# A change to a kernel

A Trainium2 kernel in raw Bass for eight cores. Each change is traced through the code before it is run; then its result is given, and at the end why.

## The inputs

From the reference program:

~~~python
D_MODEL = 1024
BATCH = 1
SEQ = 2048
DEPTH = 2
CHUNK = 64
Q_BLOCK = 128
N_A_LAYERS = DEPTH // 2
N_B_LAYERS = DEPTH - N_A_LAYERS
A_HEADS = 8
A_NOPE = 128
A_ROPE = 64
A_VDIM = 128
A_QK = A_NOPE + A_ROPE
A_Q_LORA = 384
A_KV_LORA = 256
A_WIDTH = A_HEADS * A_VDIM
A_IN = A_Q_LORA + A_KV_LORA + A_ROPE + A_WIDTH
ROPE_THETA = 10000.0
B_Q_HEADS = 16
B_KV_HEADS = 2
B_GROUP = B_Q_HEADS // B_KV_HEADS
B_HEAD_DIM = 64
B_WIDTH = B_Q_HEADS * B_HEAD_DIM
B_KV_WIDTH = B_KV_HEADS * B_HEAD_DIM
WINDOW = 128
WIN_CHUNKS = WINDOW // CHUNK
NUM_BUCKETS = 32
MAX_DISTANCE = 128
DEEPNORM_ALPHA = (2 * DEPTH) ** 0.25
DEEPNORM_BETA = (8 * DEPTH) ** -0.25
NORM_EPS = 1e-5
MASK_VALUE = -1e30
kernel_name = "yoco_mla_swa_sink_deepnorm"
_drawn_inputs = setup_inputs
def setup_inputs(seed: int = 0) -> dict:
    key = jax.random.key(seed)
    ks = jax.random.split(key, 14)
    f32 = jnp.float32
    nrm = lambda k, shape, scale: jax.random.normal(k, shape, f32) * scale
    return {
        "x": nrm(ks[0], (BATCH, SEQ, D_MODEL), 1.0),
        "w_in_a": nrm(ks[1], (N_A_LAYERS, D_MODEL, A_IN), D_MODEL ** -0.5),
        "q_norm_a": 1.0 + nrm(ks[2], (N_A_LAYERS, A_Q_LORA), 0.02),
        "kv_norm_a": 1.0 + nrm(ks[3], (N_A_LAYERS, A_KV_LORA), 0.02),
        "w_uq_a": nrm(ks[4], (N_A_LAYERS, A_Q_LORA, A_HEADS * A_QK), A_Q_LORA ** -0.5),
        "w_ukv_a": nrm(ks[5], (N_A_LAYERS, A_KV_LORA, A_HEADS * (A_NOPE + A_VDIM)), A_KV_LORA ** -0.5),
        "w_o_a": nrm(ks[6], (N_A_LAYERS, A_WIDTH, D_MODEL), A_WIDTH ** -0.5 * DEEPNORM_BETA),
        "w_kv_shared": nrm(ks[7], (D_MODEL, 2 * B_KV_WIDTH), D_MODEL ** -0.5),
        "w_in_b": nrm(ks[8], (N_B_LAYERS, D_MODEL, 2 * B_WIDTH), D_MODEL ** -0.5),
        "sinks_b": nrm(ks[9], (N_B_LAYERS, B_Q_HEADS), 0.5),
        "w_o_b": nrm(ks[10], (N_B_LAYERS, B_WIDTH, D_MODEL), B_WIDTH ** -0.5 * DEEPNORM_BETA),
        "rel_bias_table": nrm(ks[11], (NUM_BUCKETS, B_Q_HEADS), 0.2),
        "ln_gain": 1.0 + nrm(ks[12], (DEPTH, D_MODEL), 0.02),
        "ln_bias": nrm(ks[13], (DEPTH, D_MODEL), 0.02),
    }
def setup_inputs(seed=0):
    import zlib
    import numpy as np
    out = dict(_drawn_inputs(seed))
    spreads = {}
    factors = {'w_in_a': 2.914,
     'q_norm_a': 8.0,
     'kv_norm_a': 8.0,
     'w_uq_a': 3.316,
     'w_ukv_a': 2.898,
     'w_o_a': 2.892,
     'sinks_b': 38.97,
     'rel_bias_table': 8.0}
    for name, (base, spread) in spreads.items():
        noise = np.random.default_rng([zlib.crc32(name.encode()), seed]).standard_normal(out[name].shape)
        drawn = base * np.exp(spread * noise) if base else spread * noise
        out[name] = __import__('jax').numpy.asarray(drawn.astype(out[name].dtype))
    for name, factor in factors.items():
        out[name] = (out[name] * factor).astype(out[name].dtype)
    return out
~~~

## The kernel

This version passes the check below. Parts that the changes do not touch are left out, as marked.

~~~python
import math
import numpy as np
import concourse.bass as bass
from concourse import mybir
F32 = mybir.dt.float32
F32R = mybir.dt.float32r
ALU = mybir.AluOpType
ACT = mybir.ActivationFunctionType
AX = mybir.AxisListType
P = 128
D = 1024
S = 2048
NCORES = 8
KD = D // P
CH = 512
NCH = S // CH
EPS = 1e-5
DEPTH = 2
ALPHA = (2 * DEPTH) ** 0.25
BIG = 2.0 ** 100
Q_LORA, KV_LORA, ROPE, NOPE, VD, HA = 384, 256, 64, 128, 128, 8
QT, KT = Q_LORA // P, KV_LORA // P
HALF = ROPE // 2
GATE0 = Q_LORA + KV_LORA + ROPE
SCALE = float(NOPE + ROPE) ** -0.5
OWN = S // NCORES
BLOCKS = OWN // P + 1
NQ = BLOCKS * P
FIRST = S // P - BLOCKS
Q0 = FIRST * P
KBS = S // P
CHUNK = 64
HB, BD, GROUPS, BUCKETS = 16, 64, 2, 32
BAND = 2 * P
LINE = 3 * P
PAIRS = HB // 2
LEAD = KD
XR = 12
OR = 5
NOWN = QT + KD
WARM = 10
WR = 9
NW = 4 * KD
def r(ap):
    return ap.bitcast(F32)
def need(eng, sem, count):
    if count > 0:
        eng.wait_ge(sem, count)
def product(nc, out, wh, wl, ah, al, first, last):
    nc.tensor.matmul(out, wh, ah, start=first, stop=False)
    nc.tensor.matmul(out, wh, al, start=False, stop=False)
    return nc.tensor.matmul(out, wl, ah, start=False, stop=last)
def attention_steps():
# ... lines 54 to 56 left out
    def q_units(h):
        return [[("QR", h // 2)]] * (h % 2 == 0) + [[("QN", h)]]
    def pv_units(h):
        groups = [[("T", h, 2)]] + [[("T", h, kt), ("PV", h, kt - 3)] for kt in range(3, KBS)]
        return groups + [[("PV", h, KBS - 3)], [("PV", h, KBS - 2)], [("PV", h, KBS - 1), ("O", h)]]
    def behind(h, i, work):
        softmax = [("E", h, i, kb) for kb in range(NCH)] + [("N", h, i)]
        steps = []
        for kb in range(NCH):
            steps.append(("S", h, i, kb))
            if i == 0 and h > 0 and kb >= 2:
                steps.append(("T", h - 1, kb - 2))
        steps.append(("M", h, i))
        every = 2 if len(work) >= 2 * len(softmax) else 1
        for n in range(max(len(work), len(softmax))):
            last = softmax[n // every:n // every + 1] if (n + 1) % every == 0 else []
            unit = work[n] if n < len(work) else []
            steps += last + unit if last and last[0][0] == "N" else unit + last
        return steps
    steps = sum(q_units(0) + k_units(0)[:3] + rotated(0) + k_units(0)[3:] + v_units(0, 0, 2), [])
    for h in range(HA):
        even = h % 2 == 0 and h > 0
        first = pv_units(h - 1)[:-3] if h else v_units(0, 2, 5)
        second = pv_units(h - 1)[-3:] if h else v_units(0, 5, 8)
# ... lines 81 to 89 left out
def build(nc, x_t, x_rows_in, w_kv_a, w_own, gains, key_turn_in, key_table_in, key_mask_in, query_mask_in, w_u, w_up, w_ring, w_kv,
          ln_gain, ln_bias, sinks, rel_table, onehot, swa_key_mask_in, swa_query_mask_in, ident_in, out):
    BASE = -(-nc.sbuf_base // 1024) * 1024
    KB = 1024
    def at(name, where, shape, dt=F32):
        return nc.alloc_sbuf_tensor_at(name, shape, dt, offset=BASE + int(where * KB))
# ... lines 96 to 102 left out
    PT = 4
# ... lines 104 to 111 left out
    UW, PW = (QT + KT) * P, KT * 2 * VD + QT * P
# ... lines 113 to 127 left out
    OWN_AT = [(96, 108), (100, 112), (104, 116), (64, 88), (68, 92)]
# ... lines 129 to 131 left out
    LAT = KT * P
# ... lines 133 to 177 left out
    bank = [nc.alloc_psum_tensor(f"bank{i}", [P, CH], F32) for i in range(8)]
    line = nc.dram_tensor("bias_line", [HB, P, LINE], F32).ap()
    sem = lambda name: nc.alloc_semaphore(name)
    sems = lambda name, n: [sem(f"{name}{i}") for i in range(n)]
    WP = KD
# ... lines 183 to 187 left out
    mask_in, mask_done, key_mask_done = sem("mask_in"), sem("mask_done"), sem("key_mask_done")
    kv_read, sq_done, sq_split, ssq_done = sem("kv_read"), sem("sq_done"), sem("sq_split"), sem("ssq_done")
    sq_added, sq_hi_done = sem("sq_added"), sem("sq_hi_done")
    SQ_PLACE = (2, 0, 1)
# ... lines 192 to 199 left out
    STEPS = attention_steps()
    WORK = [st for st in STEPS if st[0] in ("T", "K", "QN", "QR", "V")]
    UNIT = {u: n for n, u in enumerate(WORK)}
    HIGH = {u: n for n, u in enumerate([u for u in WORK if u[0] != "QR"])}
# ... lines 204 to 207 left out
    LATE_BLOCK = HA * BLOCKS - 2
    def prob_of(b, c0, c1):
        return prob_late[b - LATE_BLOCK][:, c0:c1] if b >= LATE_BLOCK else prob[:, b % 4, c0:c1]
# ... lines 211 to 219 left out
    def w_ready(eng, m):
        eng.wait_ge(w_split, m + 1)
    HIGH_FILL = [("w", 1, 0), ("w", 1, 1), ("w", 2, 0), ("w", 2, 1), ("g", 0), ("w", 3, 0), ("w", 3, 1), ("g", 1), ("w", 4, 0),
                 ("w", 4, 1), ("g", 2), ("g", 3), ("g", 4), ("g", 5)]
    LOW_FILL = [(), (), ("w", 1, 0), ("w", 1, 1), ("w", 2, 0), ("w", 2, 1), ("g", 0), ("w", 3, 0), ("w", 3, 1), ("g", 1),
                ("w", 4, 0), ("w", 4, 1), ("g", 2), ("g", 3), ("g", 4), ("g", 5)]
    EARLY = 5
    LATE = range(PAIRS - 3, PAIRS)
# ... lines 228 to 246 left out
    ORDER = (1, 2, 0)
    last_exp = score_no(HA - 1, BLOCKS - 1, NCH - 1) + 1
    all_pv = HA * KBS
    with nc.Block() as block:
        @block.sync
        def _(sp):
            def load_x(j):
                need(sp, x_used, j - XR + 1)
                sp.dma_start(x_raw[:, j % XR, :], x_t[j]).then_inc(x_loaded[j % XR], 16)
            def load_own(o):
                need(sp, own_done, o - OR + 1)
                if 3 <= o < OR:
                    sp.wait_ge(x_used, 3 * KD)
                sp.dma_start(own_raw[o % OR][:, :, :], w_own[o]).then_inc(own_loaded[o % OR], 16)
# ... lines 261 to 264 left out
            def load_table(c):
                sp.dma_start(key_turn[:, c, :], key_turn_in[:, c * CH:(c + 1) * CH]).then_inc(table_in, 16)
# ... lines 267 to 269 left out
            for j in range(XR, NCH * KD):
                load_x(j)
                if j >= XR + 2 and j % 2 == 0 and (j - XR - 2) // 2 < NCH:
                    load_table((j - XR - 2) // 2)
                if j >= 2 * KD and j % 4 == 3 and (j - 2 * KD) // 4 < 3:
                    load_own((j - 2 * KD) // 4)
                if j == 2 * KD + 6:
# ... lines 277 to 294 left out
            def load_w(m):
                before = m - WR
                if KD <= before:
                    sp.wait_ge(tile_done, before - KD + 1)
                elif before == KD - 1:
                    sp.wait_ge(half_done, 2 * BLOCKS)
                elif before >= 0:
                    sp.wait_ge(w_used, before + 1)
                sp.dma_start(w_raw[slot(m)][:, :], w_ring[m]).then_inc(w_loaded[slot(m)], 16)
            for h in range(HA - 1):
# ... lines 305 to 308 left out
                if h == 5:
                    sp.wait_ge(line_copied, 1)
                    sp.dma_start(line, line_sb[:, :].unsqueeze(1).broadcast_to(list(line.shape))).then_inc(line_stored, 16)
                if h % 2 == 0 and h + 2 < HA:
                    sp.wait_ge(work_done, UNIT["V", h // 2, 7] + 1)
                    sp.dma_start(up_raw[:, :], w_up[h // 2 + 1]).then_inc(up_loaded, 16)
# ... lines 315 to 332 left out
            def load_bias(n):
                need(sp, swa_max, 4 * (n - 1))
                sp.dma_start(bias[:, n % 2, :, :], bands[:, 2 * n:2 * n + 2, :]).then_inc(bias_in[n % 2], 16)
# ... lines 336 to 353 left out
        def _(pool):
            pool.memset(r(ones[:, :]), 1.0).then_inc(consts_set, 1)
            pool.memset(eps[:, :], EPS).then_inc(consts_set, 1)
            for part in (last_hi, last_lo):
                pool.memset(r(part[:, 0:P]), 0.0).then_inc(consts_set, 1)
            def rotate_key(c):
                both, whole = rot_k[:, c % 2, :], rot_k[0:ROPE, c % 2, :]
                pool.wait_ge(rms_done, c + 1)
                pool.wait_ge(rk_swapped, 2 * c + 2)
                pool.wait_ge(table_in, 16 * NCH)
                pool.tensor_tensor(both, both, key_turn[:, c, :], ALU.mult).then_inc(rk_parts, 1)
                pool.wait_ge(rk_parts, c + 1)
                pool.wait_ge(rk_moved, c + 1)
                pool.tensor_tensor(whole, whole, rot_moved[:, :], ALU.add).then_inc(rk_sum, 1)
            def key_low(c):
                keys = slice(c * CH, (c + 1) * CH)
                pool.wait_ge(rk_sum, c + 1)
                pool.wait_ge(rk_hi, 2 * c + 2)
                pool.tensor_tensor(kr[ROPE:, keys], rot_k[0:ROPE, c % 2, :], r(kr[0:ROPE, keys]), ALU.subtract).then_inc(kr_split, 1)
            for c in range(NCH):
                rotate_key(c)
                key_low(c)
                pool.wait_ge(kr_split, c + 1)
            def split_u(h):
                pool.wait_ge(u_loaded, 16 * (h + 1))
                pool.tensor_copy(u_hi[:, :], u_raw[:, :]).then_inc(u_hi_done, 1)
                pool.wait_ge(u_hi_done, h + 1)
                pool.tensor_tensor(u_lo[:, :], u_raw[:, :], r(u_hi[:, :]), ALU.subtract).then_inc(u_split, 1)
            def split_up(p):
                pool.wait_ge(up_loaded, 16 * (p + 1))
                pool.tensor_copy(up_hi[:, :], up_raw[:, :]).then_inc(up_hi_done, 1)
                pool.wait_ge(up_hi_done, p + 1)
                pool.tensor_tensor(up_lo[:, :], up_raw[:, :], r(up_hi[:, :]), ALU.subtract).then_inc(up_split, 1)
            def normalise(h, i):
                b = block_no(h, i)
                pool.wait_ge(rinv_done, b + 1)
                for kb in range(NCH):
                    tile = prob_of(b, kb * CH, kb * CH + width(i, kb))
                    pool.tensor_scalar(tile, tile, rinv[:, b % 2:b % 2 + 1], 1.0, ALU.mult, ALU.mult).then_inc(norm_done, 1)
            def rotate_queries(p):
                raw, rotated, swapped = (rot_q[:, n, :] for n in range(3))
                cos, sin = query_table[:, 0, :], query_table[:, 1, :]
                pool.wait_ge(work_free, UNIT["QR", p] + 1)
                if p == 0:
                    pool.wait_ge(consts_in, 48)
                need(pool, norm_done, NCH * block_no(2 * p - 1, 1))
                pool.wait_ge(up_split, p + 1)
                for n in range(4):
                    to, from_ = (slice(x * HALF, (x + 1) * HALF) for x in (n, n ^ 1))
                    pool.tensor_tensor(swapped[to], raw[from_], sin[from_], ALU.mult).then_inc(rq_parts, 1)
                    pool.wait_ge(rq_parts, 5 * p + n + 1)
                pool.tensor_tensor(rotated, raw, cos, ALU.mult).then_inc(rq_parts, 1)
                pool.wait_ge(rq_parts, 5 * p + 5)
                pool.tensor_tensor(rotated, rotated, swapped, ALU.add).then_inc(rq_sum, 1)
                pool.wait_ge(rq_sum, p + 1)
            split_u(0)
            split_up(0)
            rotate_queries(0)
            for h in range(HA):
                if h + 1 < HA:
                    split_u(h + 1)
                for i in range(BLOCKS):
                    normalise(h, i)
                    if i == 0 and h % 2 == 1 and h + 1 < HA:
                        rotate_queries((h + 1) // 2)
                if h % 2 == 0 and h + 2 < HA:
                    split_up(h // 2 + 1)
            def swa_normalise(n):
                pool.wait_ge(swa_rinv, n + 1)
                for u in range(4):
                    tile = prob_b[:, n % 2, u, :]
                    pool.tensor_scalar(tile, tile, rinvb[:, n % 2, u:u + 1], 1.0, ALU.mult, ALU.mult).then_inc(swa_norm, 1)
            def gated_split(n):
                pool.wait_ge(swa_gated, 2 * n + 2)
                pool.tensor_copy(gb_hi[:, n, :], gate_b[:, n, :]).then_inc(gb_hi_done, 1)
                pool.wait_ge(gb_hi_done, n + 1)
                pool.tensor_tensor(gb_lo[:, n, :], gate_b[:, n, :], r(gb_hi[:, n, :]), ALU.subtract).then_inc(gb_split, 1)
            for n in range(PAIRS):
                if n >= 4:
                    gated_split(n - 4)
                swa_normalise(n)
            gated_split(PAIRS - 4)
            pool.wait_ge(affine_b_in, 32)
            pool.wait_ge(rstd_done, BLOCKS + 1)
            pool.wait_ge(centred, BLOCKS + 1)
            y = y_rows[:, 1, :]
            pool.tensor_scalar(y, y, rstd[:, BLOCKS % 2, 1:2], 1.0, ALU.mult, ALU.mult).then_inc(pool_row_scaled, 1)
            pool.wait_ge(pool_row_scaled, 1)
            pool.tensor_tensor(y, y, affine_b[:, 1, :], ALU.add).then_inc(pool_row_done, 1)
        @block.tensor
        def _(pe):
            def sum_squares(g):
                pe.wait_ge(sq_split, g + 1)
                if 0 < g < NCH:
                    pe.wait_ge(rms_done, g)
                o, n = bank[6 if g < NCH else 7][:, 0:sq_width(g)], sq_width(g)
                nc.tensor.matmul(o, ones[:, :], sq_hi[:, 0:n], start=True, stop=False)
                nc.tensor.matmul(o, ones[:, :], sq_lo[:, 0:n], start=False, stop=True).then_inc(ssq_done, 1)
            pe.wait_ge(consts_set, 2)
            for n in range(WARM):
                nc.tensor.matmul(bank[7][:, :].rearrange("p (a n) -> p a n", a=4), ones[:, :],
                                 ones[:, :].unsqueeze(1).broadcast_to([P, 4, P]), start=True, stop=True)
            for c in range(NCH):
                need(pe, kv_read, c - 1)
                need(pe, c_done, (c - 1) * KT)
                for k in range(KD):
                    j = c * KD + k
                    pe.wait_ge(wkv_split, 2 * k + 2)
# ... lines 462 to 469 left out
                    last.then_inc(x_used, 1)
                    if k == 3 and c > 0:
                        sum_squares(c - 1)
            own0 = Q0 - (NCH - 1) * CH
# ... lines 474 to 495 left out
            def claim(unit):
                need(pe, work_free, UNIT[unit] - 2)
                return work_bank(unit)
# ... lines 499 to 501 left out
            for st in STEPS:
# ... lines 503 to 543 left out
                elif st[0] == "S":
                    _, h, i, kb = st
                    if i == 0 and kb == 0:
                        pe.wait_ge(rq_split, h + 1)
                        pe.wait_ge(work_free, UNIT["QN", h] + 1)
                    if h == 0 and i == 0:
                        pe.wait_ge(kr_split, kb + 1)
                        if kb == 0:
# ... lines 552 to 595 left out
            def turn_rows(seq, t):
                pe.wait_ge(row_done, seq + 1)
                for b in range(2):
                    need(pe, x_turn_split, 2 * seq + b - 1)
                    for j in range(4):
                        k = b * 4 + j
                        last = nc.tensor.transpose(bank[4 + b][:, j * P:(j + 1) * P], y_rows[:, t, k * P:(k + 1) * P], ident[:, :])
                    last.then_inc(x_turned, 1)
            rows = lambda t: slice(t * P, (t + 1) * P)
            for seq, t in enumerate(ORDER):
# ... lines 606 to 609 left out
                for k in range(KD):
# ... lines 611 to 613 left out
                    for n in range(2):
# ... lines 615 to 617 left out
                        if k == KD - 1:
                            last.then_inc(half_done, 1)
                    if seq == BLOCKS - 1 and k < KD - 1:
                        last.then_inc(w_used, 1)
                    if seq == BLOCKS - 1 and k == 5:
                        turn_rows(1, ORDER[1])
                if seq == 1:
# ... lines 625 to 641 left out
            def keys_and_values():
                pe.wait_ge(x_turn_split, 6)
                pe.wait_ge(kvw_split, 1)
                for j, out_ in ((1, bank[7]), (0, bank[6])):
                    for k in range(KD):
                        last = product(nc, out_[:, 0:NQ], kvw_hi[:, j, k, :], kvw_lo[:, j, k, :], xt_hi[:, k, :], xt_lo[:, k, :],
                                       k == 0, k == KD - 1)
                    last.then_inc(kv_done, 1)
            def turn_values():
                pe.wait_ge(v_copied, 1)
                for j in range(BLOCKS):
                    last = nc.tensor.transpose(bank[7][:, j * P:(j + 1) * P], v_turn[:, j * P:(j + 1) * P], ident[:, :])
                last.then_inc(v_turned, 1)
# ... lines 655 to 676 left out
            TILES = [(0, 0, 0), (0, 0, 1), (1, 0, 0), (1, 0, 1), (1, 1, 0), (1, 1, 1), (2, 1, 0), (2, 1, 1)]
            def swa_turn(n):
                pe.wait_ge(swa_norm, 4 * n + 4)
                for b in range(2):
                    need(pe, swa_turn_split, 2 * (n - 1) + b + 1)
                    if n == 0:
                        pe.wait_ge(x_turn_split, 6)
                    for j in range(4):
                        key, row, a = TILES[4 * b + j]
                        at_ = (key - row) * P
                        last = nc.tensor.transpose(bank[4 + b][:, j * P:(j + 1) * P], prob_b[:, n % 2, 2 * a + row, at_:at_ + P],
                                                   ident[:, :])
                    last.then_inc(swa_turned, 1)
            def swa_values(n):
# ... lines 691 to 697 left out
                for key, t0, t1, o0 in ((1, 2, 6, 0), (0, 0, 2, 0), (2, 6, 8, 2 * P)):
                    hi, lo = (x[:, n % 2, t0:t1, :].rearrange("p a n -> p (a n)") for x in (ptb_hi, ptb_lo))
                    o = out_[:, o0:o0 + (t1 - t0) * P]
                    for x, (a, b) in enumerate(((vs_hi, hi), (vs_hi, lo), (vs_lo, hi))):
                        last = nc.tensor.matmul(o, a[:, key, kv, :], b, start=key == 1 and x == 0, stop=key == 2 and x == 2,
                                                skip_group_check=True)
                last.then_inc(swa_pv, 1)
            def output_b(t, n, k0, k1):
                for k in range(k0, k1):
                    m = 3 * KD + k
                    w_ready(pe, m)
                    pe.wait_ge(gb_split, k + 1)
                    cols = slice(n * CH, (n + 1) * CH)
                    last = product(nc, bank[2 * (1 - t) + n][:, :], gb_hi[:, k, rows(t)], gb_lo[:, k, rows(t)],
                                   w_hi[slot(m)][:, cols], w_lo[slot(m)][:, cols], k == 0, k == KD - 1)
                if k1 == KD:
                    last.then_inc(half_done, 1)
# ... lines 715 to 750 left out
        def _(act):
            copy = lambda out_, in_: nc.scalar.activation(out_, in_, ACT.Copy)
            def x_high(j):
                act.wait_ge(x_loaded[j % XR], 16 * (j // XR + 1))
                copy(x_hi[:, j % XR, :], x_raw[:, j % XR, :]).then_inc(x_hi_done, 1)
            def square(place, src, width_):
                nc.scalar.activation(sq[:, place, 0:width_], src, ACT.Square).then_inc(sq_done, 1)
            def square_high(g):
                act.wait_ge(sq_added, sq_adds(g + 1))
                need(act, ssq_done, g)
                copy(sq_hi[:, 0:sq_width(g)], sq[:, 0, 0:sq_width(g)]).then_inc(sq_hi_done, 1)
            def kv_squares(c):
                act.wait_ge(x_used, (c + 1) * KD)
                need(act, sq_split, c)
                for n in range(KT):
                    square(n, bank[3 * (c % 2) + n][:, :], CH)
                need(act, kv_read, c)
                copy(rot_low[:, :], bank[3 * (c % 2) + KT][ROPE:, :]).then_inc(rk_low, 1)
            def key_swap(c):
                act.wait_ge(kv_read, c + 1)
                for n in range(2):
                    to = slice(ROPE + n * HALF, ROPE + (n + 1) * HALF)
                    copy(rot_k[to, c % 2, :], rot_k[(1 - n) * HALF:(2 - n) * HALF, c % 2, :]).then_inc(rk_swapped, 1)
            def key_move(c):
                act.wait_ge(rk_parts, c + 1)
                need(act, rk_sum, c)
                copy(rot_moved[:, :], rot_k[ROPE:, c % 2, :]).then_inc(rk_moved, 1)
            def key_high(c):
                keys = slice(c * CH, (c + 1) * CH)
                act.wait_ge(rk_sum, c + 1)
                copy(kr[0:ROPE, keys], rot_k[0:ROPE, c % 2, :]).then_inc(rk_hi, 1)
                copy(krm[0:ROPE, keys], rot_k[0:ROPE, c % 2, :]).then_inc(rk_hi, 1)
            def kv_rms(c):
                act.wait_ge(ssq_done, c + 1)
                need(act, c_done, c * KT)
                if c == 0:
                    act.wait_ge(consts_set, 2)
                nc.scalar.activation(rms[:, :], bank[6][:, :], ACT.Sqrt, bias=eps[:, 0:1], scale=1.0 / KV_LORA).then_inc(rms_done, 1)
            def kv_high(c):
                keys = slice(c * CH, (c + 1) * CH)
                act.wait_ge(c_done, (c + 1) * KT)
                copy(ckv_hi[:, :, keys], c_norm[:, :, :]).then_inc(c_hi, 1)
            def wkv_high(p):
                k = slice(p, p + 1)
                act.wait_ge(wkv_loaded[p], 16)
                copy(wkv_hi[:, k, :], wkv_raw[:, k, 0:LAT]).then_inc(wkv_hi_done, 1)
                copy(w_rope[:, k, 0:ROPE], wkv_raw[:, k, LAT:]).then_inc(wkv_hi_done, 1)
            def own_high(o):
                act.wait_ge(own_loaded[o % OR], 16 * (o // OR + 1))
                copy(own_hi[o % OR][:, :, :], own_raw[o % OR][:, :, :]).then_inc(own_hi_done, 1)
            nc.scalar.preload_act_table_set("sqrt_and_others")
            for p in range(WP):
                wkv_high(p)
                x_high(p)
            for j in range(NCH * KD):
                c, k = j // KD, j % KD
                if c > 0 and k == 0:
                    kv_squares(c - 1)
                if c > 0 and k == 1:
                    square_high(c - 1)
                    if c > 1:
                        key_move(c - 2)
                if c > 0 and k == 3:
                    kv_rms(c - 1)
                if j + LEAD < NCH * KD:
                    x_high(j + LEAD)
                elif j % 2 == 0:
                    own_high((j + LEAD - NCH * KD) // 2)
                if c > 0 and k == 1:
                    key_swap(c - 1)
                if c > 1 and k == 2:
                    kv_high(c - 2)
                if c > 1 and k == 3:
                    key_high(c - 2)
            kv_squares(NCH - 1)
            def q_squares(t):
                act.wait_ge(own_done, t + 1)
                if t > 0:
                    act.wait_ge(sq_split, NCH)
                square(SQ_PLACE[t], bank[t][:, 0:NQ], NQ)
            square_high(NCH - 1)
            key_move(NCH - 2)
            key_swap(NCH - 1)
            kv_high(NCH - 2)
            key_high(NCH - 2)
            own_high(4)
            q_squares(0)
            kv_rms(NCH - 1)
            key_move(NCH - 1)
            own_high(5)
            q_squares(1)
            kv_high(NCH - 1)
            key_high(NCH - 1)
            own_high(6)
            act.wait_ge(mask_in, 32)
            for s in range(4):
                copy(qr_lm[ROPE:, s, :], query_mask[ROPE:, :]).then_inc(mask_done, 1)
            q_squares(2)
            square_high(NCH)
            own_high(7)
            act.wait_ge(ssq_done, NCH + 1)
            nc.scalar.activation(rms_q[:, :], bank[7][:, 0:NQ], ACT.Sqrt, bias=eps[:, 0:1], scale=1.0 / Q_LORA).then_inc(rms_q_done, 1)
            nc.scalar.preload_act_table_set("silu_and_others")
            own_high(8)
            for g in range(KD):
                o = QT + g
                act.wait_ge(own_done, o + 1)
                nc.scalar.activation(gate[:, g, :], own_bank(o)[:, 0:NQ], ACT.Silu).then_inc(gate_done, 1)
                if g == 1:
                    act.wait_ge(kr_split, NCH)
                    act.wait_ge(cq_done, QT)
                    copy(cq_hi[:, :, :], cq_raw[:, :, :]).then_inc(cq_hi_done, 1)
                if g in (1, 2):
                    own_high(8 + g)
                if g == 3:
                    copy(krm[ROPE:, :], mask_raw[ROPE:, :]).then_inc(key_mask_done, 1)
            nc.scalar.preload_act_table_set("exp_and_others")
            def w_high(m):
                act.wait_ge(w_loaded[slot(m)], 16 * (m // WR + 1))
                copy(w_hi[slot(m)][:, :], w_raw[slot(m)][:, :]).then_inc(w_hi_done, 1)
            def w_high_half(m, half):
                act.wait_ge(w_loaded[slot(m)], 16 * (m // WR + 1))
                if m > 0:
                    act.wait_ge(score_done, last_exp)
                cols = slice(half * CH, (half + 1) * CH)
                last = copy(w_hi[slot(m)][:, cols], w_raw[slot(m)][:, cols])
                if half == 1:
                    last.then_inc(w_hi_done, 1)
            def gated_head_high(h):
                act.wait_ge(gated_done, h + 1)
                act.wait_ge(score_done, last_exp)
                copy(g_hi[:, h, :], gate[:, h, :]).then_inc(g_hi_done, 1)
            for st in STEPS:
                if st in HIGH:
                    n = UNIT[st]
                    act.wait_ge(work_done, n + 1)
                    b = work_bank(st)
                    if st[0] == "K":
                        copy(k_hi[:, st[2] * CH:(st[2] + 1) * CH], b[:, :]).then_inc(work_hi, 1)
                    elif st[0] == "QN":
                        copy(q_hi[:, st[1] % 2, :], b[:, 0:NQ]).then_inc(work_hi, 1)
                    elif st[0] == "V":
                        dst = v_hi[:, 2 * st[2]:2 * st[2] + 2, :].rearrange("p a n -> p (a n)")
                        copy(dst, b[:, :]).then_inc(work_hi, 1)
                    else:
                        _, h, kt = st
                        i0 = max(0, kt - FIRST)
                        dst = last_hi[:, P:] if i0 == BLOCKS - 1 else pt_hi[kt % PT][:, i0 * P:]
                        copy(dst, b[:, i0 * P:NQ]).then_inc(work_hi, 1)
                elif st[0] == "RH":
                    h = st[1]
# ... lines 902 to 914 left out
                if st in (("V", 2, 6), ("V", 2, 7)):
                    w_high_half(0, st[2] - 6)
                if st[0] == "PV" and st[1] == HA - 1 and st[2] < len(HIGH_FILL):
                    what, *of = HIGH_FILL[st[2]]
                    if what == "w":
# ... lines 920 to 931 left out
            def root(row):
                act.wait_ge(mean_done, row + 1)
                nc.scalar.activation(rstd[:, row % 2, 0:1], mv[:, 1:2], ACT.Sqrt, bias=eps[:, 0:1], scale=1.0).then_inc(std_done, 1)
            def turn_high(seq, t):
                for b in range(2):
                    act.wait_ge(x_turned, 2 * seq + b + 1)
                    copy(xt_hi[:, b * 4:(b + 1) * 4, t * P:(t + 1) * P],
                         bank[4 + b][:, :].rearrange("p (a n) -> p a n", a=4)).then_inc(x_turn_hi, 1)
# ... lines 940 to 950 left out
            def gate_tile(n):
                act.wait_ge(tile_done, n + 1)
                nc.scalar.activation(gate_b[:, n, :], tile_bank(n)[:, 0:OWN], ACT.Silu).then_inc(gate_b_done, 1)
            GATE_TURNS = [(12, 13), (14, 15), (16, 17), (18,), (19,), (20,), (21,), (22,)]
# ... lines 955 to 985 left out
            def query_high(n):
                act.wait_ge(tile_done, KD + n + 1)
                if n == 0:
                    act.wait_ge(half_added, 2 * BLOCKS)
                need(act, swa_scored, 4 * (n - 1))
                for a in range(2):
                    src = bank[2 + n % 2][a * BD:(a + 1) * BD, 0:OWN]
                    for twice in range(2):
                        nc.scalar.activation(qb_hh[twice * BD:(twice + 1) * BD, n % 2, a, :], src, ACT.Copy, scale=BD ** -0.5)\
                            .then_inc(qb_hi_done, 1)
            def swa_softmax(n):
                act.wait_ge(swa_neg, n + 1)
                for u in range(4):
                    p = prob_b[:, n % 2, u, :]
                    nc.scalar.activation(p, p, ACT.Exp, bias=nmaxb[:, n % 2, u:u + 1], scale=1.0,
                                         accum_out=sumb[:, n % 2, u:u + 1]).then_inc(swa_exp, 1)
                for a in range(2):
                    nc.scalar.activation(esink[:, n % 2, 2 * a:2 * a + 2], nmaxb[:, n % 2, 2 * a:2 * a + 2], ACT.Exp,
                                         bias=sink[:, 2 * n + a:2 * n + a + 1], scale=1.0).then_inc(swa_sink, 1)
            def swa_turn_high(n):
                for b in range(2):
                    act.wait_ge(swa_turned, 2 * n + b + 1)
                    need(act, swa_pv, n - 1)
                    copy(ptb_hi[:, n % 2, 4 * b:4 * b + 4, :].rearrange("p a n -> p (a n)"), bank[4 + b][:, :]).then_inc(swa_turn_hi, 1)
            def gated_high(n):
                act.wait_ge(swa_gated, 2 * n + 2)
                act.wait_ge(gb_split, n)
                copy(gb_hi[:, n, :], gate_b[:, n, :]).then_inc(gb_hi_done, 1)
            TURNS = {3: 23, 4: 24, 5: 25, 6: 26, 7: 27, 8: 28, 9: 29, 10: 30, 11: 31}
# ... lines 1015 to 1030 left out
        @block.vector
        def _(dve):
            tt = nc.vector.tensor_tensor
            def low(dst, src, hi):
                return tt(dst, src, r(hi), ALU.subtract)
            def wkv_low(p):
                k = slice(p, p + 1)
                dve.wait_ge(wkv_hi_done, 2 * p + 2)
                low(w_rope[:, k, ROPE:], wkv_raw[:, k, LAT:], w_rope[:, k, 0:ROPE]).then_inc(wkv_split, 1)
                low(wkv_lo[:, k, 0:LAT], wkv_raw[:, k, 0:LAT], wkv_hi[:, k, :]).then_inc(wkv_split, 1)
            def x_low(j):
                dve.wait_ge(x_hi_done, j + 1)
                low(x_lo[:, j % XR, :], x_raw[:, j % XR, :], x_hi[:, j % XR, :]).then_inc(x_split, 1)
            def own_low(o):
                dve.wait_ge(own_hi_done, o + 1)
                low(own_lo[o % OR][:, :, :], own_raw[o % OR][:, :, :], own_hi[o % OR][:, :, :]).then_inc(own_split, 1)
            def add_squares(g, count):
                for n in range(1, count):
                    a = sq[:, 0, 0:sq_width(g)]
                    need(dve, sq_added, sq_adds(g) + n - 1)
                    tt(a, a, sq[:, n, 0:sq_width(g)], ALU.add).then_inc(sq_added, 1)
            def square_low(g):
                dve.wait_ge(sq_hi_done, g + 1)
                n = sq_width(g)
                low(sq_lo[:, 0:n], sq[:, 0, 0:n], sq_hi[:, 0:n]).then_inc(sq_split, 1)
            def kv_read_out(c):
                dve.wait_ge(sq_done, (c + 1) * KT)
                add_squares(c, KT)
                dve.wait_ge(rk_low, c + 1)
                need(dve, kr_split, c - 1)
                tt(rot_k[0:ROPE, c % 2, :], bank[3 * (c % 2) + KT][0:ROPE, :], rot_low[:, :], ALU.add).then_inc(kv_read, 1)
            def kv_norm(c):
                if c == 0:
                    dve.wait_ge(gain_in, 16)
                need(dve, ckv_split, c)
                dve.wait_ge(rms_done, c + 1)
                nc.vector.reciprocal(rms[:, :], rms[:, :]).then_inc(rinv_k, 1)
                dve.wait_ge(rinv_k, c + 1)
                for n in range(KT):
                    nc.vector.scalar_tensor_tensor(out=c_norm[:, n, :], in0=bank[3 * (c % 2) + n][:, :], scalar=gain[:, n:n + 1],
                                                   in1=rms[:, :], op0=ALU.mult, op1=ALU.mult).then_inc(c_done, 1)
            def kv_low(c):
                keys = slice(c * CH, (c + 1) * CH)
                dve.wait_ge(c_hi, c + 1)
                low(ckv_lo[:, :, keys], c_norm[:, :, :], ckv_hi[:, :, keys]).then_inc(ckv_split, 1)
            for p in range(WP):
                wkv_low(p)
                x_low(p)
            for j in range(NCH * KD):
                c, k = j // KD, j % KD
                if c > 0 and k == 0:
                    kv_read_out(c - 1)
                if c > 0 and k == 1:
                    square_low(c - 1)
                if j + LEAD < NCH * KD:
                    x_low(j + LEAD)
                elif j % 2 == 0:
                    own_low((j + LEAD - NCH * KD) // 2)
                if c > 1 and k == 2:
                    kv_low(c - 2)
                if c > 0 and k == 3:
                    kv_norm(c - 1)
            kv_read_out(NCH - 1)
            def q_read_out(t):
                dve.wait_ge(sq_done, NCH * KT + t + 1)
                nc.vector.tensor_copy(cq_raw[:, t, :], bank[t][:, 0:NQ]).then_inc(own_read, 1)
            square_low(NCH - 1)
            kv_low(NCH - 2)
            own_low(4)
            q_read_out(0)
            kv_norm(NCH - 1)
            own_low(5)
            q_read_out(1)
            kv_low(NCH - 1)
            own_low(6)
            q_read_out(2)
            add_squares(NCH, QT)
            square_low(NCH)
            own_low(7)
            dve.wait_ge(rms_q_done, 1)
            nc.vector.reciprocal(rms_q[:, :], rms_q[:, :]).then_inc(rinv_k, 1)
            dve.wait_ge(rinv_k, NCH + 1)
            dve.wait_ge(own_read, QT)
            for t in range(QT):
                nc.vector.scalar_tensor_tensor(out=cq_raw[:, t, :], in0=cq_raw[:, t, :], scalar=gain[:, KT + t:KT + t + 1],
                                               in1=rms_q[:, :], op0=ALU.mult, op1=ALU.mult).then_inc(cq_done, 1)
            own_low(8)
            dve.wait_ge(cq_hi_done, 1)
            low(cq_lo[:, :, :], cq_raw[:, :, :], cq_hi[:, :, :]).then_inc(cq_split, 1)
            own_low(9)
            own_low(10)
            def w_low(m):
                dve.wait_ge(w_hi_done, m + 1)
                low(w_lo[slot(m)][:, :], w_raw[slot(m)][:, :], w_hi[slot(m)][:, :]).then_inc(w_split, 1)
            def w_low_half(m, half):
                dve.wait_ge(w_hi_done, m + 1)
                cols = slice(half * CH, (half + 1) * CH)
                last = low(w_lo[slot(m)][:, cols], w_raw[slot(m)][:, cols], w_hi[slot(m)][:, cols])
                if half == 1:
                    last.then_inc(w_split, 1)
            def gated_head_low(h):
                dve.wait_ge(g_hi_done, h + 1)
                low(g_lo[:, h, :], gate[:, h, :], g_hi[:, h, :]).then_inc(g_split, 1)
            for st in STEPS:
                if st in HIGH:
                    b = work_bank(st)
                    dve.wait_ge(work_hi, HIGH[st] + 1)
                    if st[0] == "K":
                        keys = slice(st[2] * CH, (st[2] + 1) * CH)
                        low(k_lo[:, keys], b[:, :], k_hi[:, keys]).then_inc(work_free, 1)
                    elif st[0] == "QN":
                        low(q_lo[:, st[1] % 2, :], b[:, 0:NQ], q_hi[:, st[1] % 2, :]).then_inc(work_free, 1)
                    elif st[0] == "V":
                        hi, lo = (x[:, 2 * st[2]:2 * st[2] + 2, :].rearrange("p a n -> p (a n)") for x in (v_hi, v_lo))
                        low(lo, b[:, :], hi).then_inc(work_free, 1)
                    else:
                        _, h, kt = st
                        i0, s = max(0, kt - FIRST), kt % PT
                        hi, lo = (last_hi[:, P:], last_lo[:, P:]) if i0 == BLOCKS - 1 else (pt_hi[s][:, i0 * P:], pt_lo[s][:, i0 * P:])
                        low(lo, b[:, i0 * P:NQ], hi).then_inc(work_free, 1)
                elif st[0] == "QR":
                    pair, b = st[1], work_bank(st)
                    dve.wait_ge(work_done, UNIT[st] + 1)
                    need(dve, rq_split, 2 * pair)
                    nc.vector.tensor_copy(rot_q[:, 0, :], b[:, 0:NQ]).then_inc(work_free, 1)
                elif st[0] == "RL":
                    h = st[1]
                    dve.wait_ge(rq_hi, 2 * h + 2)
                    part = slice(h % 2 * ROPE, (h % 2 + 1) * ROPE)
                    low(qr_lm[0:ROPE, h % 4, :], rot_q[part, 1, :], qr_hh[part, h % 4, :]).then_inc(rq_split, 1)
                elif st[0] == "S":
# ... lines 1162 to 1184 left out
                if st in (("V", 3, 6), ("V", 3, 7)):
                    w_low_half(0, st[2] - 6)
                if st[0] == "PV" and st[1] == HA - 1 and st[2] < len(LOW_FILL) and LOW_FILL[st[2]]:
                    what, *of = LOW_FILL[st[2]]
                    if what == "w":
# ... lines 1190 to 1196 left out
            def add_half(row, t, x, bank0, n):
                y, cols = y_rows[:, t, :], slice(n * CH, (n + 1) * CH)
                dve.wait_ge(half_done, 2 * row + n + 1)
                nc.vector.scalar_tensor_tensor(out=y[:, cols], in0=x[:, cols], scalar=ALPHA, in1=bank[bank0 + n][:, :],
                                               op0=ALU.mult, op1=ALU.add).then_inc(half_added, 1)
                dve.wait_ge(half_added, 2 * row + n + 1)
                nc.vector.bn_stats(stats[:, n, :], y[:, cols]).then_inc(stat_done, 1)
            def centre(row, t, affine):
                y = y_rows[:, t, :]
                dve.wait_ge(stat_done, 2 * row + 2)
                nc.vector.bn_aggr(mv[:, :], stats[:, :, :]).then_inc(mean_done, 1)
                dve.wait_ge(mean_done, row + 1)
                nc.vector.scalar_tensor_tensor(out=y, in0=y, scalar=mv[:, 0:1], in1=affine[:, 0, :], op0=ALU.subtract,
                                               op1=ALU.mult).then_inc(centred, 1)
            def inverse(row):
                dve.wait_ge(std_done, row + 1)
                nc.vector.reciprocal(rstd[:, row % 2, 1:2], rstd[:, row % 2, 0:1]).then_inc(rstd_done, 1)
            def scaled(row, t, affine, cols):
                dve.wait_ge(rstd_done, row + 1)
                dve.wait_ge(centred, row + 1)
                y = y_rows[:, t, cols]
                nc.vector.scalar_tensor_tensor(out=y, in0=y, scalar=rstd[:, row % 2, 1:2], in1=affine[:, 1, cols], op0=ALU.mult,
                                               op1=ALU.add).then_inc(row_done, 1)
            def layer_norm(row, t, x, bank0, affine):
                for n in range(2):
                    add_half(row, t, x, bank0, n)
                centre(row, t, affine)
                inverse(row)
                scaled(row, t, affine, slice(0, D))
            def turn_low(seq, t):
                for b in range(2):
                    dve.wait_ge(x_turn_hi, 2 * seq + b + 1)
                    to = (slice(None), slice(b * 4, (b + 1) * 4), slice(t * P, (t + 1) * P))
                    low(xt_lo[to], bank[4 + b][:, :].rearrange("p (a n) -> p a n", a=4), xt_hi[to]).then_inc(x_turn_split, 1)
# ... lines 1231 to 1260 left out
            def query_low(n):
                dve.wait_ge(qb_hi_done, 4 * n + 4)
                for a in range(2):
                    src = bank[2 + n % 2][a * BD:(a + 1) * BD, 0:OWN]
                    nc.vector.scalar_tensor_tensor(out=qb_lm[0:BD, n % 2, a, :], in0=src, scalar=BD ** -0.5,
                                                   in1=r(qb_hh[0:BD, n % 2, a, :]), op0=ALU.mult, op1=ALU.subtract).then_inc(qb_split, 1)
# ... lines 1267 to 1279 left out
            def swa_inverse(n):
                dve.wait_ge(swa_exp, 4 * n + 4)
                dve.wait_ge(swa_sink, 2 * n + 2)
                tt(den[:, n % 2, :], sumb[:, n % 2, :], esink[:, n % 2, :], ALU.add).then_inc(swa_den, 1)
                dve.wait_ge(swa_den, n + 1)
                nc.vector.reciprocal(rinvb[:, n % 2, :], den[:, n % 2, :]).then_inc(swa_rinv, 1)
            def swa_turn_low(n):
                for b in range(2):
                    dve.wait_ge(swa_turn_hi, 2 * n + b + 1)
                    hi, lo = (x[:, n % 2, 4 * b:4 * b + 4, :].rearrange("p a n -> p (a n)") for x in (ptb_hi, ptb_lo))
                    low(lo, bank[4 + b][:, :], hi).then_inc(swa_turn_split, 1)
            def gating(n):
                dve.wait_ge(swa_pv, n + 1)
                for a in range(2):
                    part = slice(a * BD, (a + 1) * BD)
                    src = bank[6 + n % 2][part, :].rearrange("p (b a n) -> p b a n", b=2, a=2)[:, :, a, :]
                    g = gate_b[part, n, :].rearrange("p (b n) -> p b n", b=2)
                    tt(g, src, g, ALU.mult).then_inc(swa_gated, 1)
            def gated_low(n):
                dve.wait_ge(gb_hi_done, n + 1)
                low(gb_lo[:, n, :], gate_b[:, n, :], gb_hi[:, n, :]).then_inc(gb_split, 1)
            LOWS = {0: 20, 1: 21, 2: 22, 3: 23, 4: 24, 5: 25, 6: 26, 7: 27, 8: 28, 9: 29, 10: 30, 11: 31}
# ... lines 1302 to 1331 left out
def rope_constants():
    power = -np.arange(HALF, dtype=np.float32) / np.float32(HALF)
    inv = (10000.0 ** power.astype(np.float64)).astype(np.float32)
    angle = inv[:, None] * np.arange(S, dtype=np.float32)[None, :]
    c, s = np.cos(angle), np.sin(angle)
    return np.stack([np.concatenate([c, c]), np.concatenate([s, -s])], 1).astype(np.float32)
def bucket_constants():
    rel = np.arange(1 - BAND, P + 1)
    n = np.abs(rel)
    ratio = np.log(np.maximum(n, 1).astype(np.float32) / np.float32(8)) / np.float32(math.log(16))
    large = np.minimum(8 + (ratio * np.float32(8)).astype(np.int32), 15)
    bucket = np.where(rel > 0, 16, 0) + np.where(n < 8, n, large)
    return (np.arange(BUCKETS)[:, None] == bucket[None, :]).astype(np.float32)
# ... lines 1345 to 1366 left out
def tiles(w):
    return w.reshape(KD, P, -1, P).transpose(2, 1, 0, 3)
def kernel(**inputs):
# ... lines 1370 to 1407 left out
    args = [nc.dram_tensor("in_" + n, maps[0]["in_" + n].shape, F32, kind="ExternalInput").ap() for n in order]
    out = nc.dram_tensor("out_rows", [OWN, D], F32, kind="ExternalOutput").ap()
# ... lines 1410 to 1413 left out
~~~

## The check

Each version is built for the chip and then run in the instruction-level simulator with its race detector on. The run must end, and the outputs must be finite and agree with the reference within bounds. A version can fail by a data race, a semaphore race, a deadlock, NaN or inf, wrong values, a read of memory that it has not written, or a refusal by the build. The simulator fills memory that was never written with NaN and refuses most reads of bytes that still belong to an earlier tile.

## Change 1, to the kernel above

~~~diff
--- before.py
+++ after.py
@@ -406,6 +406,7 @@
                 pool.wait_ge(rq_parts, 5 * p + 5)
                 pool.tensor_tensor(rotated, rotated, swapped, ALU.add).then_inc(rq_sum, 1)
                 pool.wait_ge(rq_sum, p + 1)
+            pool.wait_ge(sq_split, NCH + 1)
             split_u(0)
             split_up(0)
             rotate_queries(0)
@@ -806,22 +807,21 @@
                 c, k = j // KD, j % KD
                 if c > 0 and k == 0:
                     kv_squares(c - 1)
+                    square_high(c - 1)
+                if c > 1 and k == 0:
+                    kv_high(c - 2)
+                if c > 1 and k == 1:
+                    key_move(c - 2)
                 if c > 0 and k == 1:
-                    square_high(c - 1)
-                    if c > 1:
-                        key_move(c - 2)
-                if c > 0 and k == 3:
+                    key_swap(c - 1)
                     kv_rms(c - 1)
                 if j + LEAD < NCH * KD:
                     x_high(j + LEAD)
                 elif j % 2 == 0:
                     own_high((j + LEAD - NCH * KD) // 2)
-                if c > 0 and k == 1:
-                    key_swap(c - 1)
-                if c > 1 and k == 2:
-                    kv_high(c - 2)
                 if c > 1 and k == 3:
                     key_high(c - 2)
+            kv_high(NCH - 2)
             kv_squares(NCH - 1)
             def q_squares(t):
                 act.wait_ge(own_done, t + 1)
@@ -831,22 +831,21 @@
             square_high(NCH - 1)
             key_move(NCH - 2)
             key_swap(NCH - 1)
-            kv_high(NCH - 2)
+            kv_rms(NCH - 1)
             key_high(NCH - 2)
             own_high(4)
             q_squares(0)
-            kv_rms(NCH - 1)
             key_move(NCH - 1)
             own_high(5)
             q_squares(1)
             kv_high(NCH - 1)
             key_high(NCH - 1)
+            q_squares(2)
+            square_high(NCH)
             own_high(6)
             act.wait_ge(mask_in, 32)
             for s in range(4):
                 copy(qr_lm[ROPE:, s, :], query_mask[ROPE:, :]).then_inc(mask_done, 1)
-            q_squares(2)
-            square_high(NCH)
             own_high(7)
             act.wait_ge(ssq_done, NCH + 1)
             nc.scalar.activation(rms_q[:, :], bank[7][:, 0:NQ], ACT.Sqrt, bias=eps[:, 0:1], scale=1.0 / Q_LORA).then_inc(rms_q_done, 1)
@@ -1080,25 +1079,24 @@
                 c, k = j // KD, j % KD
                 if c > 0 and k == 0:
                     kv_read_out(c - 1)
+                    square_low(c - 1)
+                if c > 1 and k == 0:
+                    kv_low(c - 2)
                 if c > 0 and k == 1:
-                    square_low(c - 1)
+                    kv_norm(c - 1)
                 if j + LEAD < NCH * KD:
                     x_low(j + LEAD)
                 elif j % 2 == 0:
                     own_low((j + LEAD - NCH * KD) // 2)
-                if c > 1 and k == 2:
-                    kv_low(c - 2)
-                if c > 0 and k == 3:
-                    kv_norm(c - 1)
+            kv_low(NCH - 2)
             kv_read_out(NCH - 1)
             def q_read_out(t):
                 dve.wait_ge(sq_done, NCH * KT + t + 1)
                 nc.vector.tensor_copy(cq_raw[:, t, :], bank[t][:, 0:NQ]).then_inc(own_read, 1)
             square_low(NCH - 1)
-            kv_low(NCH - 2)
+            kv_norm(NCH - 1)
             own_low(4)
             q_read_out(0)
-            kv_norm(NCH - 1)
             own_low(5)
             q_read_out(1)
             kv_low(NCH - 1)
~~~

### Trace

1. The diff, hunk by hunk.
 - Pool: a wait `sq_split >= NCH + 1` is added before `split_u(0)`.
 - ACT loop: `square_high` and `kv_high` go to k=0, and `key_swap` and `kv_rms` to k=1. They touch sq_hi, ckv_hi, rot_k, rms and bank 6.
 - ACT between loop and tail: `kv_high(NCH - 2)` runs before `kv_squares(NCH - 1)`.
 - ACT tail: `kv_rms(NCH - 1)` precedes `key_high(NCH - 2)`, while `q_squares(2)` and `square_high(NCH)` precede `own_high(6)`.
 - DVE loop: `square_low` and `kv_low` go to k=0, and `kv_norm` to k=1.
 - DVE tail: `kv_low(NCH - 2)` goes before `kv_read_out(NCH - 1)`, and `kv_norm(NCH - 1)` before `own_low(4)`.

2. First trip, c=1, k=0. ACT `kv_squares(0)` waits for x_used 8 and brings sq_done to 2 and rk_low to 1. DVE `kv_read_out(0)` adds the squares, and then kv_read becomes 1. ACT `square_high(0)` waits for that add, and DVE `square_low(0)` waits for sq_hi_done 1. Each engine reaches its producing call before its dependent wait, so k=0 advances.

3. At k=1, does `kv_rms(0)` block x tiles that PE needs first? It waits for ssq_done 1, from `sum_squares(0)` after PE's c=1, k=3 products (j=11). ACT and DVE have issued x_high and x_low only up to 8+8=16 at that point, which covers 11. SP tile loads follow x_used and do not wait on rms. No cycle.

4. Middle trip, c=2. `kv_high(0)` waits for c_done 2, produced by `kv_norm(0)` at c=1, k=1. `kv_low(0)` waits for c_hi 1. `kv_norm(1)` then needs ckv_split 1, which `kv_low(0)` gives, so c_norm is not overwritten early. `key_move(0)` needs rk_parts 1: Pool has rms_done 1 and rk_swapped 2 from c=1, and the last table load follows `load_x(20)`, needing x_used 9. That is reachable. `kv_rms(1)` needs c_done 2 before replacing rms, and `sum_squares(1)` waits for rms_done 1 before rewriting bank 6.

5. Last trip, c=3. own_high runs for 0 to 3 at j=24, 26, 28, 30, giving own_hi_done 4. After the loop `kv_high(2)` waits for c_done 6, given by `kv_norm(2)` at k=1, and DVE's `kv_low(2)` waits for c_hi 3. Then `kv_squares(3)` and `kv_read_out(3)` pair up, since kr_split 2 needs `key_high(1)` from c=3, k=3.

6. `kv_rms(3)` now runs before `own_high(4)`. It needs ssq_done 4 from `sum_squares(3)`, whose PE call is in left-out lines. Its position relative to own tile 4 cannot be settled here.

7. ACT tail: can `own_high(6)` stand behind `square_high(NCH)`? ACT now issues `own_high(4)`, `own_high(5)`, `q_squares(1)`, `kv_high(3)`, `key_high(3)`, `q_squares(2)`, `square_high(4)`, `own_high(6)`. Before `square_high(4)`, own_hi_done is 6. That call begins with `act.wait_ge(sq_added, sq_adds(g + 1))`.

8. The only increments of sq_added are in DVE's `add_squares`. Chunks 0 to 3 contribute one each, so 4. The query group, `add_squares(NCH, QT)`, adds two, making 6. The body of `sq_adds` is left out, but the wait `sq_adds(g) + n - 1` inside `add_squares` fixes it as the count before group g; the argument 5 means 6.

9. DVE's unchanged tail is `kv_low(NCH - 1)`, `own_low(6)`, `q_read_out(2)`, `add_squares(NCH, QT)`. `own_low(6)` begins with `dve.wait_ge(own_hi_done, o + 1)`, hence 7. Its seventh increment is at the end of ACT's `own_high(6)`.

10. So ACT stands at sq_added >= 6 with 4 present, and DVE stands at own_hi_done >= 7 with 6 present. Each value comes only from behind the other's wait. The Trainium skill states that ScalarE and VectorE queues are strict FIFO, so neither call can be overtaken. In the old order `own_high(6)` came before `square_high(NCH)`.

11. The Pool wait needs sq_split 5, from `square_low(4)` behind the same DVE block; Pool stops too. By itself that wait would be satisfiable, as `kr_split` work on Pool precedes it.

12. Weighing: the loop moves close by their counts. The ACT/DVE cycle over own tile 6 and the query squares does not depend on timing. No earlier race or bad value appears in the printed lines. The forecast is a hang in the tail of the projection phase.

Verdict before the run: it deadlocks (chance of passing: 2 in 100).

### Result

The version deadlocked.

~~~text
DeadlockException: Deadlock detected!
simulate(): machine quiescent with 16 timeline(s) still parked — deadlock:
  Core 0: DVE waits for ACT, ACT waits for DVE.
  Core 0: DVE is stuck at I-6461 (TensorTensor, kernel.py:1034): own_hi_done (Sem130) is 6 and must be >= 7. ACT I-5360 (Activation, kernel.py:753) would add 1, but comes 2 instructions after I-5357, where ACT is stuck; 4 more instructions would add to it.
  Core 0: ACT
~~~

## Trying a fix

Step 10 found this fault. The message's DVE line, own_hi_done 6 against 7, is `own_low(6)`; I-5360 is the unissued `own_high(6)`, behind I-5357 in `square_high(NCH)`. ACT's own line is cut. DVE must take the query squares before tile 6, as ACT now does.

~~~diff
--- before.py
+++ after.py
@@ -1101,8 +1101,8 @@
             q_read_out(1)
             kv_low(NCH - 1)
-            own_low(6)
             q_read_out(2)
             add_squares(NCH, QT)
             square_low(NCH)
+            own_low(6)
             own_low(7)
             dve.wait_ge(rms_q_done, 1)
~~~

`q_squares(2)` now lets DVE bring sq_added to 6 with only six own tiles split; `square_high(NCH)`, `square_low(NCH)`, `own_high(6)` and `own_low(6)` then follow in turn. No count changes. Reaching own_hi_done 6 also shows that `kv_rms(3)` was passed. The residual risk is a left-out PE wait or a buffer overlap that the deadlock hid; neither is indicated by the printed waits. Chance of passing: 87 in 100.

The patched version passed the check.

The run confirms that moving `own_low(6)` below `square_low(NCH)` ends the deadlock and that the rest of change 1 passes with it; it was simulated, the patched version not being run on a chip. The patch cures the fault and adds no wait. It gives up only the place of own tile 6's low part ahead of the query squares on DVE. By the same counts, moving `own_high(6)` back above `square_high(NCH)` would also serve, at the cost of part of the change; that was not run.

## Why change 1 failed

The deciding rule is that two waits on two strict FIFO engines are never satisfied when the increments of each stand behind the other. The waits are in the code and the FIFO is in the Trainium skill's PSUM page. Before the change, ACT issued `own_high(6)` ahead of `square_high(NCH)`, and DVE took `own_low(6)` ahead of `add_squares(NCH, QT)`, so ACT's increment did not stand behind a wait for the query sums. A chip would hang too, though that was not run.

The trace in hindsight. The forecast of a hang was right, and by the real cause. Steps 7 to 10 decided it.

Step 1 is false in "`key_swap` and `kv_rms` to k=1": `key_swap(c - 1)` already ran at k=1 and only moved ahead of `x_high`; `kv_rms` alone came from k=3. Step 7's list of ACT's calls leaves out `q_squares(0)` and `key_move(NCH - 1)`, which stand between `own_high(4)` and `own_high(5)`; its count of 6 is unaffected.

Step 6 rested on left-out PE lines. The first run settles it: `own_hi_done` at 6 means ACT had passed `kv_rms(NCH - 1)`. Step 8 inferred `sq_adds` from its use, its body being left out. Step 11's blocked Pool wait follows from the code, but the printed message does not name Pool. That wait stays in the patched version, where `square_low(NCH)` can be reached.

To carry over. When calls are reordered on one in-order engine, write its tail beside the tail of the engine it exchanges semaphores with. Check for each wait that its increments do not stand behind a wait of the partner that only instructions behind the first wait can satisfy.
